# A change to a kernel

A Trainium2 kernel in raw Bass. Each change is traced through the code before it is run; then its result is given, and at the end why.

## The inputs

From the reference program:

~~~python
D_MODEL = 1024
BATCH = 1
SEQ = 256
DEPTH = 2
CTX_LEN = 256
GRID_W = 64
N_MIXERS = 2
FFN_DIM = 2816
N_FOURIER_GROUPS = 4
FOURIER_GROUP_DIM = D_MODEL // N_FOURIER_GROUPS
RET_HEADS = 4
RET_QK_DIM = D_MODEL // RET_HEADS
RET_V_DIM = 2 * D_MODEL // RET_HEADS
RET_QK_TOTAL = RET_HEADS * RET_QK_DIM
RET_V_TOTAL = RET_HEADS * RET_V_DIM
RET_IN_DIM = 2 * RET_QK_TOTAL + 2 * RET_V_TOTAL
RET_CHUNK = 128
ROPE_BASE = 10000.0
N_MOD = 9
NORM_EPS = 1e-6
N_FOURIER_LAYERS = (DEPTH + N_MIXERS - 1) // N_MIXERS
N_RET_LAYERS = DEPTH // N_MIXERS
D_FF = 2816
HG_DK = 128
HG_HEADS = D_MODEL // HG_DK
HG_DV = D_MODEL // HG_HEADS
HG_WK = HG_HEADS * HG_DK
HG_WV = HG_HEADS * HG_DV
HG_CHUNK = 64
ATT_PATTERNS = ((128, 1), (512, 4), (2048, 16))
ATT_GROUPS = 3
ATT_HEADS = 4
ATT_DH = 128
ATT_W = ATT_GROUPS * ATT_HEADS * ATT_DH
ATT_OUT = ATT_HEADS * ATT_DH
ROPE_THETA = 10000.0
EPS = 1e-6
P_IN = sum(SPLIT_SIZES)
_drawn_inputs = setup_inputs
def setup_inputs(seed=0):
    out = dict(first_inputs(seed))
    for name, value in second_inputs(seed + 1).items():
        if name != "x":
            out[name + "_2"] = value
    return out
def setup_inputs(seed=0):
    import zlib
    import numpy as np
    out = dict(_drawn_inputs(seed))
    spreads = {}
    factors = {'ada_b': 2.926,
     'norm_g': 4.055,
     'four_b': 8.0,
     'hgrn_lb_logits_2': 3.436,
     'attn_q_norm_2': 8.0,
     'attn_k_norm_2': 8.0}
    for name, (base, spread) in spreads.items():
        noise = np.random.default_rng([zlib.crc32(name.encode()), seed]).standard_normal(out[name].shape)
        drawn = base * np.exp(spread * noise) if base else spread * noise
        out[name] = __import__('jax').numpy.asarray(drawn.astype(out[name].dtype))
    for name, factor in factors.items():
        out[name] = (out[name] * factor).astype(out[name].dtype)
    return out
~~~

## The kernel

This version passes the check below. Parts that the changes do not touch are left out, as marked.

~~~python
from contextlib import ExitStack
import numpy as np
import concourse.bass as bass
from concourse import mybir
F32 = mybir.dt.float32
F32R = mybir.dt.float32r
I32 = mybir.dt.int32
ALU = mybir.AluOpType
ACT = mybir.ActivationFunctionType
AXX = mybir.AxisListType.X
ds = bass.ds
P = 128
D = 1024
DC = D // P
# ... lines 15 to 56 left out
def build(nc, A, out, stop=None):
# ... lines 58 to 86 left out
    for l in range(DEPTH):
        for j in range(2):
            if j:
                if l == 0:
                    phase("four", DC, DC, columns(A["four_w"][0], 0, DC, 0))
                else:
# ... lines 93 to 98 left out
                    lo, hi = columns(A["ret_w_out"][0], 0, 8, 0, 2), columns(A["ret_w_out"][0], 8, 8, 0, 2)
                    phase("ret_out", 2 * DC, 8, lambda it, s, lo=lo, hi=hi: (hi if s % 2 else lo)(it, s // 2))
            ffn_phases(f"a{l}{j}", A["ffn_w_gate"][l, j], A["ffn_w_up"][l, j], A["ffn_w_down"][l, j])
    for l in range(DEPTH):
# ... lines 103 to 107 left out
        for n, i in (("hi", 2), ("hq", 0), ("hf", 1), ("hg", 3)):
# ... lines 109 to 115 left out
    count = dict(norm=0, ffn=0, t=0, hi=0, lo=0, sq=0, ss=0, src="x_in")
    def norm(T, gain, mod, mode):
        a = dict(n=count["norm"], src=count["src"], T=T, gain=gain, mod=mod, mode=mode, t0=count["t"],
                 hi0=count["hi"], lo0=count["lo"], streams=T // SEQ, sq0=count["sq"],
# ... lines 120 to 127 left out
        if mode != "x":
            count["t"] += DC * a["streams"]
        if mode in ("split", "split2"):
            count["hi"] += DC * a["streams"]
            count["lo"] += DC
# ... lines 133 to 137 left out
    def mixer_order():
        units = [(ph, it, s) for ph, n in (("att_qk", 6), ("att_v", 3), ("hi", 2), ("hq", 2), ("hf", 2), ("hg", 2),
# ... lines 140 to 175 left out
    for l in range(DEPTH):
        T2 = 2 * SEQ if l == 0 else SEQ
        ffn(f"a{l}0", 2 * SEQ, (l, 2), norm(2 * SEQ, None, (l, 0), "split"))
        a = norm(2 * SEQ, None, (l, 1), "plain" if l == 0 else "split")
# ... lines 180 to 199 left out
    with ExitStack() as ctx:
        def sb(name, shape, dt=F32):
            return ctx.enter_context(nc.sbuf_tensor(name, shape, dt))
        def sem(name):
            return ctx.enter_context(nc.semaphore(name))
# ... lines 205 to 245 left out
        t_full = at("t_full", [P, DC, 512], 48)
# ... lines 247 to 253 left out
        four_a = at("four_a", [P, 4, 4, 512], 64)
# ... lines 255 to 281 left out
        g_pr = at("g_pr", [P, HH, SEQ], 68)
        g_g = at("g_g", [P, HH, SEQ], 76)
        a_s = at("a_s", [P, 1152], 84)
        a_pt = at("a_pt", [P, 1152], 89)
        a_sq = [at(f"a_sq{s}", [P, SEQ], 94 + s) for s in range(SLOTS)]
        a_rr = [at(f"a_rr{u}", [P, SEQ], 98 + u) for u in range(2)]
        amask = at("amask", [P, 1152], 110)
        rope2 = at("rope2", [P, 2, SEQ], 115)
        hmask = at("hmask", [P, 8, P], 117, I32)
        g_k = at("g_k", [P, HH, SEQ], 36)
        g_ps = at("g_ps", [P, HH, SEQ], 44)
        g_d = at("g_d", [P, HH, SEQ], 52)
        g_a = [at(f"g_a{j}", [P, 2, 3, P], (84, 87, 90, 32)[j]) for j in range(4)]
        g_rr = at("g_rr", [P, SEQ], 93)
        gates = at("gates", [P, 16, SEQ], 94)
        oa_hi = at("oa_hi", [P, HH, SEQ], 60, F32R)
        oa_lo = at("oa_lo", [P, HH, SEQ], 36, F32R)
        m_hi = at("m_hi", [P, DC, SEQ], 44, F32R)
        m_lo = at("m_lo", [P, DC, SEQ], 52, F32R)
        m_f = [at(f"m_f{p}", [P, SEQ], 84 + p) for p in range(2)]
        m_t = [at(f"m_t{p}", [P, SEQ], 86 + p) for p in range(2)]
        tok_out = at("tok_out", [P, 2, D], 24)
        a_v = [w[:, 0:AG, DC:KMAX, :] for w in w_f32]
        def g_v(t, half):
            return raw[2 * t + half][:, DC:KMAX, :]
        onehot = mod[:].rearrange("p l j k s -> p (l j k s)")[:, 0:2 * P - 1]
        bank = [ctx.enter_context(nc.psum_tensor(f"bank{i}", [P, 512], F32)) for i in range(8)]
        landed = [sem(f"landed{s}") for s in range(SLOTS)]
        hi_done = [sem(f"hi_done{s}") for s in range(SLOTS)]
        lo_done = [sem(f"lo_done{s}") for s in range(SLOTS)]
        mm_done = [sem(f"mm_done{s}") for s in range(SLOTS)]
        bank_free = [sem(f"bank_free{s}") for s in range(SLOTS)]
        h_rounded = [sem(f"h_rounded{p}") for p in range(2)]
        h_done = [sem(f"h_done{p}") for p in range(2)]
        in_sem = sem("in_sem")
        x_landed = sem("x_landed")
        lg_landed = sem("lg_landed")
        trig_landed = sem("trig_landed")
        first_landed = [sem(f"first_landed{i}") for i in range(2 * DC)]
        first_mm = sem("first_mm")
        first_sum = sem("first_sum")
        first_cols = sem("first_cols")
        ada_landed = [sem(f"ada_landed{i}") for i in range(2)]
        ada_used = [sem(f"ada_used{i}") for i in range(2)]
        ada_sum = sem("ada_sum")
        ada_cols = sem("ada_cols")
        tab_sem = sem("tab_sem")
        vec_t = sem("vec_t")
        vec_ready = sem("vec_ready")
        silc = sem("silc")
        x_t = sem("x_t")
        x_in = sem("x_in")
        x_fin = sem("x_fin")
        ss_done = sem("ss_done")
        stat = sem("stat")
        sq_act = sem("sq_act")
        rooted = sem("rooted")
        rstd_done = sem("rstd_done")
        rstd_spread = sem("rstd_spread")
        t_done = sem("t_done")
        xhi = sem("xhi")
        xn = sem("xn")
        plain = sem("plain")
        links = {e: sem(f"link_{e}") for e in ("dve", "act", "pool")}
        f_a, f_ae, f_b, f_hi, f_lo = [sem(f"four_{n}") for n in ("a", "a_sb", "b", "hi", "lo")]
        rt = {k: sem(f"ret_{k}") for k in ("qk", "kctx", "vf", "vt", "v", "dm", "expo", "s", "p", "y", "var", "root",
                                           "yn", "yt", "z", "zlo")}
        att = {k: sem(f"att_{k}") for k in ("vf", "vt", "v", "sq", "ss", "rt", "rr", "sp", "tk", "rope", "s", "mx",
                                            "ex", "p", "pt", "pte", "o", "ohi", "olo")}
        hg = {k: sem(f"hg_{k}") for k in ("d", "mm", "cp", "x", "xe", "o", "oe", "sq", "ss", "rt", "rr", "sp",
                                          "of", "ohi", "olo", "mf", "mhi", "mlo", "zero")}
        onehot_ready = sem("onehot_ready")
        lb_d = sem("lb_d")
        lb_exp = sem("lb_exp")
        out_t = sem("out_t")
        out_ready = sem("out_ready")
        out_sem = sem("out_sem")
        VEC3 = V_KN + 2 * AG - 2 * P
        n_inputs = 1 + 14
        final_second = final_src[0] == "b" or final_src.startswith("wout") or final_src == "x_fin"
        block = ctx.enter_context(nc.Block())
        next_ks = {n: (phases[order[i + 1]]["ks"] if i + 1 < len(order) else None) for i, n in enumerate(order)}
        def chunk_ready(src, k):
            if src in ("x_in", "x_fin"):
                return (x_in if src == "x_in" else x_fin), k + 1
            it, s = divmod(2 * k + 1, SLOTS) if src == "ret_out" else divmod(k, SLOTS)
            return bank_free[s], phases[src]["first"] + it + 2
        def square_tile(a, k):
            return sq_fin[:, k, :] if a["act_from"] == 0 else silu_g[0][:, 0:a["T"]]
        def gu_rounds(f, half):
            return FC // 2 * f + (HALVES[0] // 2 if half else 0)
        class Link:
            def __init__(self, eng, s):
                self.eng, self.s, self.n = eng, s, 0
            def __call__(self, ins):
                self.n += 1
                ins.then_inc(self.s, 1)
                return self.n
            def after(self, n=None):
                self.eng.wait_ge(self.s, self.n if n is None else n)
        def rounds(eng, name, body, unroll=False):
            ph = phases[name]
            n, first = ph["rounds"], ph["first"]
            if unroll or n <= 2:
                for it in range(n - 1):
                    body(it + first, ph["ks"], it)
            else:
                with eng.Fori(0, n - 1) as it:
                    body(it + first, ph["ks"], it)
            body(n - 1 + first, next_ks[name], n - 1)
        def ada_slots(name, lag):
            s0 = SLOTS * phases[name]["first"]
            s1 = s0 + SLOTS * phases[name]["rounds"]
            return {slot + lag: (m, l, j, k) for m, (l, j, k, slot) in enumerate(ada_units) if s0 <= slot + lag < s1}
        def row_ends(name):
            return {g: u for g, u in ada_slots(name, 2).items() if u[3] == DC - 1}
        FIRST_DVE = 5
        first_order = [(1, 0), (0, 0), (1, 1), (0, 1), (1, 2), (0, 2), (1, 3), (0, 3), (1, 4), (0, 4), (1, 5), (1, 6),
                       (1, 7), (0, 5), (0, 6), (0, 7)]
        @block.sync
        def _(sp):
            def row(dst_tile, dst_row, src):
                n = src.shape[0]
                sp.dma_start(rows[dst_row:dst_row + n, dst_tile, :], src).then_inc(in_sem, 16)
            r1 = lambda ap: ap.rearrange("(r p) -> r p", p=P)
            r2 = lambda ap: ap.rearrange("l (r p) -> (l r) p", p=P)
            sp.dma_start(ident[:], const["ident"]).then_inc(in_sem, 16)
            row(0, V_AB0, r1(A["ada_b"][0]))
            row(0, V_NG, A["norm_g"].rearrange("l j (r p) -> (l j r) p", p=P))
            row(0, V_C, r1(A["c"][0]))
            row(1, 0, r1(A["ada_b"][1]))
            row(1, V_CC - P, r1(A["c_ctx"]))
            row(1, V_FIN - P, r1(A["final_g"]))
            row(1, V_FB - P, r1(A["four_b"][0]))
            row(1, V_N1 - P, r2(A["ffn1_norm_2"]))
            row(1, V_NM - P, r2(A["mix_norm_2"]))
            row(2, 0, r2(A["ffn2_norm_2"]))
            row(2, V_LB - 2 * P, r2(A["hgrn_lb_logits_2"]))
            row(2, V_ON - 2 * P, r2(A["hgrn_out_norm_2"]))
            row(2, V_QN - 2 * P, A["attn_q_norm_2"].rearrange("l g p -> (l g) p"))
            row(2, V_KN - 2 * P, A["attn_k_norm_2"].rearrange("l g p -> (l g) p"))
            sp.dma_start(lg[:], A["ret_decay"].rearrange("a b h -> a (b h)").to_broadcast([P, 8])).then_inc(lg_landed, 16)
            for i, src in enumerate((A["x"][0], A["ctx"][0])):
                sp.dma_start(tok_in[:, 2 * i:2 * i + 2, :],
                             src.rearrange("(t p) d -> p t d", p=P)).then_inc(x_landed, 16)
            for j, k in first_order:
                sp.dma_start(ada_first[DC * j + k][:], ada_source(0, j, k)).then_inc(first_landed[DC * j + k], 16)
            def load(name):
                ph = phases[name]
                extra = ada_slots(name, 6)
                def iteration(it):
# ... lines 433 to 460 left out
        def _(pe):
            def block_mm(s, k, ks, T, hi, lo):
                o = bank[s][:, 0:T]
                pe.matmul(o, whi[s][:, k, :], hi, start=(k == 0), stop=False)
                pe.matmul(o, whi[s][:, k, :], lo, start=False, stop=False)
                return pe.matmul(o, wlo[s][:, k, :], hi, start=False, stop=(k == ks - 1))
# ... lines 467 to 518 left out
            def pair(hi, lo, T):
                return lambda s, k: (hi[:, k, 0:T], lo[:, k, 0:T])
            def normed(a):
                hi, lo = (xn2_hi, xn2_lo) if a["mode"] == "split2" else (xn_hi, xn_lo)
                return pair(hi, lo, a["T"]), (lambda k: [(xn, a["lo0"] + k + 1)])
# ... lines 524 to 531 left out
                    pe.wait_ge(x_in, k - 3)
                for t in range(4):
                    mm = pe.transpose(bank[4 + k % 4][:, t * P:(t + 1) * P], tok_in[:, t, k * P:(k + 1) * P], ident[:])
                mm.then_inc(x_t, 1)
            def root_sum(a):
                tiles = a["T"] // P
                if a["act_from"]:
                    pe.wait_ge(ss_done, a["ss"] + 1)
                pe.wait_ge(sq_act, a["sq0"] + DC - a["act_from"])
                parts = ([sumsq] if a["act_from"] else []) + [square_tile(a, k) for k in range(a["act_from"], DC)]
                for c in range(tiles):
                    for n, part in enumerate(parts):
                        mm = pe.matmul(bank[4][:, c:c + 1], part[:, c * P:(c + 1) * P], ones[:, 0:1], start=(n == 0),
                                       stop=(n == len(parts) - 1))
                mm.then_inc(stat, 1)
            def root_spread(a):
                pe.wait_ge(rstd_done, a["n"] + 1)
                for c in range(a["T"] // P):
                    mm = pe.matmul(bank[7][:, c * P:(c + 1) * P], rstd[:, c:c + 1].to_broadcast([P, P]), ident[:],
                                   start=True, stop=True)
                mm.then_inc(rstd_spread, 1)
            def do_first(a):
                pe.wait_ge(silc, 1)
                for j, k in first_order:
                    if j == 0 and k < FIRST_DVE:
                        continue
                    pe.wait_ge(first_landed[DC * j + k], 16)
                    for half in range(2):
                        mm = pe.matmul(bank[2 * j + half][0:2, :], sil_c[:, k, :],
                                       ada_first[DC * j + k][:, half * 512:(half + 1) * 512],
                                       start=(k == (0 if j else FIRST_DVE)), stop=(k == DC - 1))
                        if k == DC - 1:
                            mm.then_inc(first_mm, 1)
                root_sum(a)
                root_spread(a)
                for j in (1, 0):
                    pe.wait_ge(bank_free[2 * j], 1)
                    pe.wait_ge(bank_free[2 * j + 1], 1)
                    if j == 0:
                        pe.wait_ge(first_sum, 2)
                    for c in range(DC):
                        i = 2 * (DC * j + c)
                        pe.matmul(bank[5][:, i:i + 2], ada_rows[j][0:2, c * P:(c + 1) * P], ident[0:2, 0:2], start=True,
                                  stop=(j == 1))
                        if j == 0:
                            for st in range(2):
                                mm = pe.matmul(bank[5][:, i + st:i + st + 1], ada_acc[st][:, c * P:(c + 1) * P],
                                               ones[:, 0:1], start=False, stop=(st == 1))
                mm.then_inc(first_cols, 1)
            def do_norm(a):
                if a["n"]:
                    root_sum(a)
                    root_spread(a)
            def do_ffn(a):
                hi, lo = (h2_hi, h2_lo) if a["mod"] is None else (h_hi, h_lo)
                moving, ready = normed(a["norm"])
                for half in range(2):
                    linear(f"{a['tag']}gu{half}", moving, a["T"], ready if half == 0 else None,
                           a["T"] == 2 * SEQ and a["norm"]["n"] > 0)
                    q0 = gu_rounds(a["f"], half)
                    linear(f"{a['tag']}dn{half}", pair(hi, lo, a["T"]), a["T"],
# ... lines 593 to 602 stand in the diff
                            mm = pe.matmul(bank[4 + i % 4][:], t_full[:, 2 * g + c, m * P:(m + 1) * P],
                                           dft[:, c, 0:512], start=(c == 0), stop=(c == 1))
                        mm.then_inc(f_a, 1)
                pe.wait_ge(f_ae, 16)
                for j in range(16):
                    g, lc, st = j // 4, j // 2 % 2, j % 2
                    if j >= 4:
                        pe.wait_ge(f_lo, j - 3)
                    n = 0
                    for c in range(2):
                        for part in range(2):
                            mm = pe.matmul(bank[4 + j % 4][:, 0:SEQ],
                                           four_a[:, 2 * st + c, g, part * SEQ + lc * P:part * SEQ + (lc + 1) * P],
                                           dft[:, c, 512 * part:512 * part + SEQ], start=(n == 0), stop=(n == 3))
                            n += 1
                    mm.then_inc(f_b, 1)
                linear("four", pair(xn_hi, xn_lo, 512), 512, lambda k: [(f_lo, 2 * k + 2)])
            def do_retention(a):
                _, ready = normed(a["norm"])
                for h in range(RH):
                    def tok(s):
                        return SEQ if s < 2 else 512
                    linear(f"ret_qk{h}", lambda s, k: (xn_hi[:, k, 0:tok(s)], xn_lo[:, k, 0:tok(s)]), tok,
                           ready if h == 0 else None, True)
                    linear(f"ret_v{h}", pair(xn_hi, xn_lo, 512), 512)
                    pe.wait_ge(rt["vf"], 4 * (h + 1))
                    for t in range(4):
                        if h:
                            if t < 2:
                                pe.wait_ge(rt["yn"], 2 * h)
                            else:
                                pe.wait_ge(rt["z"], 2 * h)
                        for e in range(4):
                            mm = pe.transpose(bank[4 + t][:, e * P:(e + 1) * P], r_vf[:, e, t * P:(t + 1) * P], ident[:])
                        mm.then_inc(rt["vt"], 1)
                    linear(f"ret_g{h}", pair(xn_hi, xn_lo, SEQ), SEQ)
                    pe.wait_ge(rt["qk"], 2 * (h + 1))
                    pe.wait_ge(rt["kctx"], 2 * (h + 1))
                    pe.wait_ge(rt["v"], 4 * (h + 1))
                    for j in range(4):
                        for c in range(2):
                            mm = pe.matmul(bank[4 + j][:, 0:SEQ], r_k[:, c, j * P:(j + 1) * P], r_q[:, c, :],
                                           start=(c == 0), stop=(c == 1))
                        mm.then_inc(rt["s"], 1)
                    pe.wait_ge(rt["p"], 4 * (h + 1))
                    for i in range(2):
                        for j in range(4):
                            mm = pe.matmul(bank[4 + i][:], r_p[:, j, i * P:(i + 1) * P], r_v[:, j, :],
                                           start=(j == 0), stop=(j == 3))
                        mm.then_inc(rt["y"], 1)
                    pe.wait_ge(rt["yn"], 2 * (h + 1))
                    for b in range(2):
                        for e in range(2):
                            for i in range(2):
                                mm = pe.transpose(bank[6 + b][:, e * SEQ + i * P:e * SEQ + (i + 1) * P],
                                                  r_yn[:, i, (2 * b + e) * P:(2 * b + e + 1) * P], ident[:])
                        mm.then_inc(rt["yt"], 1)
                pe.wait_ge(rt["zlo"], RH)
                linear("ret_out", lambda s, k: (z_hi[:, 8 * (s % 2) + k, :], z_lo[:, 8 * (s % 2) + k, :]), SEQ)
            def do_mixer(a):
                l = a["l"]
                moving, ready = normed(a["norm"])
                attended = pair(ob_hi, ob_lo, SEQ)
                def unit(ph, it, s):
                    name = f"{ph}{l}"
                    p = phases[name]
                    if name == f"att_qk{l}" and it == 0:
                        if s == 0:
# ... lines 671 to 792 left out
                def hspread(_):
                    pe.wait_ge(hg["rr"], l + 1)
                    for j in range(4):
                        row_spread(2 * j, 4 + (j + 1) % 4, 0, g_rr[:])
                        row_spread(2 * j + 1, 4 + (j + 1) % 4, 1, g_rr[:]).then_inc(hg["sp"], 1)
                steps_ = dict(unit=unit, sum=sum_, spread=spread, turn=turn, scores=scores, turn_probs=turn_probs,
                              attend=attend, pairs=pairs, cross=cross, values=values, hsum=hsum, hspread=hspread)
                for kind, *args in mixer_order():
                    if kind in steps_:
                        steps_[kind](*args)
                linear(f"br_a{l}", pair(oa_hi, oa_lo, SEQ), SEQ, lambda k: [(hg["olo"], 4 * l + k // 2 + 1)])
                linear(f"wout{l}", pair(m_hi, m_lo, SEQ), SEQ, lambda k: [(hg["mlo"], DC * l + k + 1)])
            do = dict(first=do_first, norm=do_norm, ffn=do_ffn, fourier=do_fourier,
                      retention=do_retention, mixer=do_mixer)
            for kind, a in steps:
                do[kind](a)
            xo = x2 if final_second else x
            for k in range(DC):
                pe.wait_ge(*chunk_ready(final_src, k))
            for t in range(2):
                for k in range(DC):
                    mm = pe.transpose(bank[4 + 2 * t + k // 4][:, (k % 4) * P:(k % 4 + 1) * P],
                                      xo[:, k, t * P:(t + 1) * P], ident[:])
                    if k % 4 == 3:
                        mm.then_inc(out_t, 1)
        @block.scalar
        def _(act):
            link = Link(act, links["act"])
            def split_hi(s, r, ks):
                if ks is None:
                    return
                act.wait_ge(landed[s], 16 * (r + 1))
                act.copy(whi[s][:, 0:ks, :], raw[s][:, 0:ks, :]).then_inc(hi_done[s], 1)
            def stream(name, evacuate=None):
                def body(r, ahead, it):
                    for s in range(SLOTS):
                        act.wait_ge(mm_done[s], r + 1)
                        if evacuate is not None:
                            evacuate(it, s, r)
                        split_hi(s, r + 1, ahead)
                rounds(act, name, body)
            act.wait_ge(vec_ready, 1)
            act.activation(sil_c[:, :, 0], vec[:, V_C:V_C + DC], ACT.Silu)
            act.activation(sil_c[:, :, 1], vec[:, V_CC:V_CC + DC], ACT.Silu).then_inc(silc, 1)
            def lower_bounds():
                act.wait_ge(lb_d, 1)
                act.activation(lbt[:, 1:3, :], lbt[:, 1:3, :], ACT.Exp).then_inc(lb_exp, 1)
            def do_first(a):
                for n, i in enumerate((2, 3, 0, 1)):
                    act.wait_ge(first_mm, n + 1)
                    act.copy(ada_rows[i // 2][0:2, (i % 2) * 512:(i % 2 + 1) * 512],
                             bank[i][0:2, :]).then_inc(bank_free[i], 1)
                    if n == 1:
                        for s in range(SLOTS):
                            split_hi(s, 0, DC)
                        take_root(a)
            def take_root(a):
                T, xt = a["T"], (x2 if a["mode"] == "split2" else x)
                for k in range(a["act_from"], DC):
                    act.wait_ge(*chunk_ready(a["src"], k))
                    act.activation(square_tile(a, k), xt[:, k, 0:T], ACT.Square).then_inc(sq_act, 1)
                act.wait_ge(stat, a["n"] + 1)
                act.activation(rstd[:, 0:T // P], bank[4][:, 0:T // P], ACT.Sqrt, scale=1.0 / D, bias=eps[:])\
                    .then_inc(rooted, 1)
            def do_norm(a):
                if a["n"]:
                    take_root(a)
                if a["mode"] == "x":
                    return
                n = a["t0"]
                for k in range(DC):
                    for st in range(a["streams"]):
                        n += 1
                        act.wait_ge(t_done, n)
                        c = slice(st * SEQ, (st + 1) * SEQ)
                        if a["mode"] == "split2":
                            act.copy(xn2_hi[:, k, :], t2_full[:, k, :]).then_inc(xhi, 1)
                            continue
                        l, j = a["mod"]
                        shift = mod[:, l, 3 * j, k, st:st + 1]
                        if a["mode"] == "plain":
                            act.activation(t_full[:, k, c], t_full[:, k, c], ACT.Identity, bias=shift).then_inc(plain, 1)
                        else:
                            act.activation(xn_hi[:, k, c], t_full[:, k, c], ACT.Identity, bias=shift).then_inc(xhi, 1)
            def do_ffn(a):
                T = a["T"]
                for half in range(2):
                    q0, r0 = gu_rounds(a["f"], half), phases[f"{a['tag']}gu{half}"]["first"]
                    def gate(it, s, r):
                        if s % 2 == 0:
                            act.wait_ge(h_done[s // 2], it + (q0 + 1))
                            act.activation(silu_g[s // 2][:, 0:T], bank[s][:, 0:T], ACT.Silu).then_inc(bank_free[s], 1)
                    stream(f"{a['tag']}gu{half}", gate)
                    if a["f"] == 0 and half == 0:
                        lower_bounds()
                    stream(f"{a['tag']}dn{half}")
# ... lines 889 to 895 stand in the diff
                    act.copy(xn_hi[:, k, st * SEQ:(st + 1) * SEQ], bank[4 + j % 4][:, 0:SEQ]).then_inc(f_hi, 1)
                stream("four")
            def do_retention(a):
                for h in range(RH):
                    act.wait_ge(rt["dm"], h + 1)
                    lf, lbk, nlb = lg[:, h:h + 1], lg[:, 4 + h:5 + h], lgb[:, 0, h:h + 1]
                    act.activation(r_m[:, 0:2, :], r_m[:, 0:2, :], ACT.Exp, scale=lf)
                    act.activation(r_p[:, 0:2, :], r_p[:, 0:2, :], ACT.Exp, scale=nlb)
                    for c in range(2):
                        act.activation(r_m[:, 2 + c, :], dist[:], ACT.Exp, scale=lf, bias=lgb[:, 1 + c, h:h + 1])
                        e = act.activation(r_p[:, 2 + c, :], dist[:], ACT.Exp, scale=nlb, bias=lgb[:, 3 + c, h:h + 1])
                    e.then_inc(rt["expo"], 1)
                    def context_keys(it, s, r):
                        if s >= 2:
                            act.copy(r_k[:, s - 2, SEQ:512], bank[s][:, SEQ:512]).then_inc(rt["kctx"], 1)
                    stream(f"ret_qk{h}", context_keys)
                    def values(it, s, r):
                        if h and s == 0:
                            act.wait_ge(rt["yt"], 2 * h)
                            act.wait_ge(rt["zlo"], h)
                        act.copy(r_vf[:, s, :], bank[s][:]).then_inc(rt["vf"], 1)
                        act.wait_ge(rt["vf"], 4 * h + s + 1)
                        act.nop().then_inc(bank_free[s], 1)
                    stream(f"ret_v{h}", values)
                    def gate(it, s, r):
                        if h and s == 0:
                            act.wait_ge(rt["z"], 2 * h)
                        act.activation(r_g[:, s, :], bank[s][:, 0:SEQ], ACT.Silu).then_inc(bank_free[s], 1)
                    stream(f"ret_g{h}", gate)
                    act.wait_ge(rt["var"], h + 1)
                    act.activation(rroot[:], mv[:, :, 1], ACT.Sqrt, bias=eps[:]).then_inc(rt["root"], 1)
                stream("ret_out")
            def do_mixer(a):
                l = a["l"]
                def take(dst, func):
                    def evacuate(s, k, r):
                        act.activation(dst[:, k, :], bank[s][:, 0:SEQ], func).then_inc(bank_free[s], 1)
                    return evacuate
                def take_qk(s, c, r):
                    if 24 * l + c >= SLOTS:
                        act.wait_ge(att["ss"], 24 * l + c - SLOTS + 1)
                    act.activation(a_sq[s][:], bank[s][:, 0:SEQ], ACT.Square).then_inc(att["sq"], 1)
                    act.copy(a_qk[:, c, :], bank[s][:, 0:SEQ]).then_inc(bank_free[s], 1)
                def take_values(n0):
                    def evacuate(s, c, r):
                        n = 5 * l + n0 + c // SLOTS
                        if s == 0 and n:
                            act.wait_ge(att["vt"], 2 * n)
                        act.copy(vfm[:, s, :], bank[s][:, 0:SEQ]).then_inc(att["vf"], 1)
                        act.wait_ge(att["vf"], 4 * n + s + 1)
                        act.nop().then_inc(bank_free[s], 1)
                    return evacuate
                takes = dict(att_qk=take_qk, att_v=take_values(0), hi=take_values(3), hq=take(g_q, ACT.Silu),
                             hf=take(g_pr, ACT.Sigmoid), hg=take(g_g, ACT.Silu), gates=take(gates, ACT.Sigmoid))
                def unit(ph, it, s):
                    p = phases[f"{ph}{l}"]
                    r = p["first"] + it
                    act.wait_ge(mm_done[s], r + 1)
                    if ph in takes:
                        takes[ph](s, SLOTS * it + s, r)
                    split_hi(s, r + 1, p["ks"] if it + 1 < p["rounds"] else next_ks[p["name"]])
# ... lines 957 to 966 left out
                def attended(hh):
                    act.wait_ge(att["o"], AH * l + hh + 1)
                    act.copy(ob_hi[:, hh, :], bank[7][:, 0:SEQ]).then_inc(att["ohi"], 1)
                def cross_out(_):
                    for j in range(4):
                        act.wait_ge(hg["x"], 2 * l + j // 2 + 1)
                        act.copy(g_a[j][:, :, 1, :], bank[4 + j // 2][:].rearrange("p (h t) -> p h t", h=4)
# ... lines 974 to 982 left out
                def hout(_):
                    for j in range(4):
                        act.wait_ge(hg["of"], 4 * l + j + 1)
                        act.copy(oa_hi[:, 2 * j:2 * j + 2, :], g_d[:, 2 * j:2 * j + 2, :]).then_inc(hg["ohi"], 1)
# ... lines 987 to 992 left out
                for it in range(p["rounds"]):
                    r = p["first"] + it
                    for s in range(SLOTS):
# ... lines 996 to 999 left out
                        act.copy(m_hi[:, k, :], m_f[k % 2][:]).then_inc(hg["mhi"], 1)
# ... lines 1001 to 1006 left out
        def _(dve):
# ... lines 1008 to 1107 left out
                dve.wait_ge(rooted, a["n"] + 1)
                dve.reciprocal(rstd[:, 0:tiles], rstd[:, 0:tiles]).then_inc(rstd_done, 1)
            def do_norm(a):
                T, xt = a["T"], (x2 if a["mode"] == "split2" else x)
                if a["n"]:
                    take_root(a)
                dve.wait_ge(rstd_spread, a["n"] + 1)
                root = bank[7]
                if a["mode"] == "x":
                    for k in range(DC):
                        if k:
                            dve.wait_ge(x_fin, k)
                        stt(x2[:, k, :], x[:, k, 0:SEQ], vec[:, a["gain"] + k:a["gain"] + k + 1], root[:, 0:SEQ],
                            ALU.mult, ALU.mult).then_inc(x_fin, 1)
                    return
                t, hi, lo = (t2_full, xn2_hi, xn2_lo) if a["mode"] == "split2" else (t_full, xn_hi, xn_lo)
                def low(k):
                    for st in range(a["streams"]):
                        c = slice(st * SEQ, (st + 1) * SEQ)
                        dve.wait_ge(xhi, a["hi0"] + a["streams"] * k + st + 1)
                        if a["mode"] == "split2":
                            i = tt(lo[:, k, c], t[:, k, c], hi[:, k, c].bitcast(F32), ALU.subtract)
                        else:
                            l, j = a["mod"]
                            i = stt(lo[:, k, c], t[:, k, c], mod[:, l, 3 * j, k, st:st + 1], hi[:, k, c].bitcast(F32),
                                    ALU.add, ALU.subtract)
                    i.then_inc(xn, 1)
                for k in range(DC):
                    for st in range(a["streams"]):
                        c = slice(st * SEQ, (st + 1) * SEQ)
                        if a["mod"] is None:
                            g = vec[:, a["gain"] + k:a["gain"] + k + 1]
                        else:
                            l, j = a["mod"]
                            g = mod[:, l, 3 * j + 1, k, st:st + 1]
                        stt(t[:, k, c], xt[:, k, c], g, root[:, c], ALU.mult, ALU.mult).then_inc(t_done, 1)
                    if k and a["mode"] != "plain":
                        low(k - 1)
                if a["mode"] != "plain":
                    low(DC - 1)
            def residual(xt, s, k, T, gate):
                for st in range(T // SEQ):
                    c = slice(st * SEQ, (st + 1) * SEQ)
                    g = gate(k, st)
                    i = stt(xt[:, k, c], bank[s][:, c], g, xt[:, k, c], ALU.mult, ALU.add)
                i.then_inc(bank_free[s], 1)
            def do_ffn(a):
                T = a["T"]
                for half in range(2):
                    def times_up(it, s, r):
                        if s % 2:
                            p = s // 2
                            dve.wait_ge(bank_free[s - 1], r + 2)
                            tt(silu_g[p][:, 0:T], silu_g[p][:, 0:T], bank[s][:, 0:T], ALU.mult).then_inc(bank_free[s], 1)
                    stream(f"{a['tag']}gu{half}", times_up)
                    if a["f"] == 0 and half == 0:
                        lower_bounds()
                    if a["mod"] is None:
                        xt, gate = x2, lambda k, st: 0.5
                    else:
                        l, j = a["mod"]
                        xt, gate = x, lambda k, st: mod[:, l, j, k, st:st + 1]
                    stream(f"{a['tag']}dn{half}", lambda it, s, r: residual(xt, s, SLOTS * it + s, T, gate), True)
            def do_fourier(a):
                for j in range(16):
                    dve.wait_ge(f_hi, j + 1)
                    k, c = j // 2, slice((j % 2) * SEQ, (j % 2 + 1) * SEQ)
                    tt(xn_lo[:, k, c], bank[4 + j % 4][:, 0:SEQ], xn_hi[:, k, c].bitcast(F32),
                       ALU.subtract).then_inc(f_lo, 1)
                def add(it, s, r):
                    k = SLOTS * it + s
                    for st in range(2):
                        c = slice(st * SEQ, (st + 1) * SEQ)
                        link(tsc(t_full[:, k, c], bank[s][:, c], vec[:, V_FB + k:V_FB + k + 1], mod[:, 0, 5, k, st:st + 1],
                                 ALU.add, ALU.mult))
                    link.after()
                    tt(x[:, k, :], x[:, k, :], t_full[:, k, :], ALU.add).then_inc(bank_free[s], 1)
                stream("four", add, True)
            def do_retention(a):
                cos, sin = rope1[:, 0, :], rope1[:, 1, :]
                for h in range(RH):
                    if h:
                        dve.wait_ge(rt["y"], 2 * h)
                    for c in range(2):
                        tsc(r_m[:, c, :], dist[:], -float(P * c), 0.0, ALU.add, ALU.max)
                        i = tsc(r_p[:, c, :], dist[:], -float(P * c), 0.0, ALU.add, ALU.min)
                    i.then_inc(rt["dm"], 1)
                    def rope(it, s, r):
                        if s % 2 == 0:
                            return
                        dst = (r_q if s == 1 else r_k)
                        b0, b1 = bank[s - 1][:, 0:SEQ], bank[s][:, 0:SEQ]
                        if 2 * h + s // 2:
                            dve.wait_ge(rt["qk"], 2 * h + s // 2)
                        if s == 3:
                            dve.wait_ge(rt["kctx"], 2 * (h + 1))
                        tt(r_t[:, 0, :], b0, cos, ALU.mult)
                        tt(r_t[:, 1, :], b1, sin, ALU.mult)
                        tt(r_t[:, 2, :], b1, cos, ALU.mult).then_inc(bank_free[s], 1)
                        tt(r_t[:, 3, :], b0, sin, ALU.mult).then_inc(bank_free[s - 1], 1)
                        dve.wait_ge(bank_free[s - 1], r + 2)
                        tt(dst[:, 0, 0:SEQ], r_t[:, 0, :], r_t[:, 1, :], ALU.subtract)
                        tt(dst[:, 1, 0:SEQ], r_t[:, 2, :], r_t[:, 3, :], ALU.add).then_inc(rt["qk"], 1)
                    stream(f"ret_qk{h}", rope, True)
                    dve.wait_ge(rt["expo"], h + 1)
                    for c in range(2):
                        stt(r_m[:, c, :], dist[:], float(P * c), r_m[:, c, :], ALU.is_ge, ALU.mult)
                        i = stt(r_p[:, c, :], dist[:], float(P * c), r_p[:, c, :], ALU.is_le, ALU.mult)
                    link(i)
                    link.after()
                    link(tt(r_m[:], r_m[:], r_p[:], ALU.add))
                    stream(f"ret_v{h}", None, True)
                    for t in range(4):
                        dve.wait_ge(rt["vt"], 4 * h + t + 1)
                        dve.tensor_copy(r_v[:, t, :], bank[4 + t][:]).then_inc(rt["v"], 1)
                    stream(f"ret_g{h}", None, True)
                    link.after()
                    for j in range(4):
                        dve.wait_ge(rt["s"], 4 * h + j + 1)
                        stt(r_p[:, j, :], bank[4 + j][:, 0:SEQ], 1.0 / 16.0, r_m[:, j, :], ALU.mult,
                            ALU.mult).then_inc(rt["p"], 1)
                    for i in range(2):
                        dve.wait_ge(rt["y"], 2 * h + i + 1)
                        link(dve.bn_stats(stats[:, i, :], bank[4 + i][:]))
                    link.after()
                    dve.bn_aggr(mv[:, 0, :], stats[:, 0, :])
                    dve.bn_aggr(mv[:, 1, :], stats[:, 1, :]).then_inc(rt["var"], 1)
                    dve.wait_ge(rt["root"], h + 1)
# ... lines 1236 to 1426 left out
        def _(pool):
# ... lines 1428 to 1433 left out
            def do_norm(a):
                T, xt = a["T"], (x2 if a["mode"] == "split2" else x)
# ... lines 1436 to 1451 left out
            def do_ffn(a):
                T = a["T"]
                hi, lo = (h2_hi, h2_lo) if a["mod"] is None else (h_hi, h_lo)
# ... lines 1455 to 1459 left out
                for half in range(2):
                    ph = phases[f"{a['tag']}gu{half}"]
                    q0 = gu_rounds(a["f"], half)
                    with pool.Fori(0, ph["rounds"]) as it:
                        for p in range(2):
                            pool.wait_ge(bank_free[2 * p + 1], it + (ph["first"] + 2))
                            full = silu_g[p][:, 0:T].unsqueeze(1)
                            pool.tensor_copy(hi[:, ds(2 * it + p, 1), 0:T], full).then_inc(h_rounded[p], 1)
                            pool.wait_ge(h_rounded[p], it + (q0 + 1))
                            tt(lo[:, ds(2 * it + p, 1), 0:T], full, hi[:, ds(2 * it + p, 1), 0:T].bitcast(F32),
# ... lines 1470 to 1504 left out
def program(nc, shapes, stop=None):
    A = {n: nc.dram_tensor(f"in_{n}", shapes[n], F32, kind="ExternalInput").ap() for n in _INS}
# ... lines 1507 to 1516 left out
~~~

## The check

Each version is built for the chip and then run in the instruction-level simulator with its race detector on. The run must end, and the outputs must be finite and agree with the reference within bounds. A version can fail by a data race, a semaphore race, a deadlock, NaN or inf, wrong values, a read of memory that it has not written, or a refusal by the build. The simulator fills memory that was never written with NaN and refuses most reads of bytes that still belong to an earlier tile.

## Change 1, to the kernel above

~~~diff
--- before.py
+++ after.py
@@ -593,10 +593,10 @@
                            lambda k: [(h_done[k % 2], q0 + k // 2 + 2)])
             def do_fourier(a):
                 pe.wait_ge(trig_landed, 48)
-                pe.wait_ge(plain, 2 * DC)
-                for m in range(4):
-                    for g in range(4):
-                        i = 4 * m + g
+                for g in range(4):
+                    pe.wait_ge(plain, 4 * (g + 1))
+                    for m in range(4):
+                        i = 4 * g + m
                         if i >= 4:
                             pe.wait_ge(f_ae, i - 3)
                         for c in range(2):
@@ -889,7 +889,7 @@
             def do_fourier(a):
                 for i in range(16):
                     act.wait_ge(f_a, i + 1)
-                    act.copy(four_a[:, i // 4, i % 4, :], bank[4 + i % 4][:]).then_inc(f_ae, 1)
+                    act.copy(four_a[:, i % 4, i // 4, :], bank[4 + i % 4][:]).then_inc(f_ae, 1)
                 for j in range(16):
                     act.wait_ge(f_b, j + 1)
                     k, st = j // 2, j % 2
~~~

### Trace

1. The hunks, in order.
   - PE, `do_fourier`: `pe.wait_ge(plain, 2 * DC)` becomes `pe.wait_ge(plain, 4 * (g + 1))` inside a loop that now has `g` outside and `m` inside. The index becomes `i = 4 * g + m`. It touches `plain`, `f_ae`, `f_a`, `t_full`, `dft` and banks 4 to 7.
   - ACT, `do_fourier`: the copy target becomes `four_a[:, i % 4, i // 4, :]`, still reading `bank[4 + i % 4]` and incrementing `f_ae`.

2. Does the ACT index match the PE order? At i=0, PE has g=0, m=0, and ACT writes `four_a[:, 0, 0]`. At i=6, g=1, m=2, bank 6, and ACT writes `four_a[:, 2, 1]`. At i=15, g=3, m=3, bank 7, and ACT writes `four_a[:, 3, 3]`. The later reader uses `four_a[:, 2 * st + c, g, ...]`, which is token tile first and group second. The layout is unchanged.

3. Does `plain` at 4(g+1) cover the operand `t_full[:, 2 * g + c, m * P:(m + 1) * P]`? ACT increments it in the order k outer, st inner, with `streams` = 512/256 = 2. After 4 increments chunks 0 and 1 hold both streams; after 8, chunks 2 and 3; after 16, chunks 6 and 7. Group g reads chunks 2g and 2g+1. Each increment rides on the ACT instruction that adds the shift, so the operand data is final. The only `plain`-mode norm printed is the one for layer 0, so the count starts at zero there. This closes on `.then_inc(plain, 1)`.

4. Are banks reused in order inside the stage? For i >= 4, `pe.wait_ge(f_ae, i - 3)`: i=4 waits 1, the copy out of bank 4; i=7 waits 4, the copy out of bank 7; i=15 waits 12, the copy of i=11 out of bank 7. These close. For i=0..3 there is no wait except `trig_landed` and `plain >= 4`. What do banks 4 to 7 hold at that moment?

5. Bank 4 first. `root_sum` fills it and ACT reads it with Sqrt, incrementing `rooted`. DVE waits for `rooted` and then increments `rstd_done`, and PE itself waits for that in `root_spread`. The reader of bank 4 has therefore finished. The printed lines show no reader of banks 5 and 6 in this norm.

6. Bank 7. `root_spread` writes `bank[7][:, c * P:(c + 1) * P]` for c=0..3, all 512 columns. DVE's `do_norm` sets `root = bank[7]` and, for every k in 0..7 and st in 0..1, runs `stt(t[:, k, c], xt[:, k, c], g, root[:, c], ALU.mult, ALU.mult).then_inc(t_done, 1)`. That is sixteen reads of bank 7, the last at k=7, st=1. Before the change PE waited for `plain` at 16; each ACT increment follows `act.wait_ge(t_done, n)`, with n counted on from this norm's `t0`, so 16 implied that all sixteen DVE reads were complete.

7. After the change, `plain >= 4` implies only `t_done >= 4`, counted within this norm, that is, k=0 and 1. PE then runs i=0, 1, 2 into banks 4, 5, 6 and i=3 into bank 7 with `start=(c == 0)`, overwriting all 512 columns. Does anything else order i=3 after the DVE reads at k=2..7? `trig_landed` counts DMAs. The `f_ae` wait begins at i=4. In `do_norm` PE's own waits end with `root_spread`, before DVE's reads begin. No line closes it: the twelve later DVE reads of bank 7 are unordered with the matmuls of i=3.

8. Could DVE always be ahead in practice? In `plain` mode DVE does not call `low`, so it runs its sixteen instructions without waiting for ACT. Timing may let it lead, but that is not an ordering. The Trainium skill's PSUM page says that a TensorE write and a VectorE read in the same bank and quadrant at once raise a collision and can return wrong data. An overwrite that arrives before k=7 would also replace the spread rstd with Fourier sums.

9. Remaining places. ACT begins its `four_a` copies only after its own `do_norm` loop, which waits for `t_done` through the sixteenth of this norm, so `four_a` writes come no earlier relative to the norm. There is no cycle: PE at i=4 waits for ACT, which waits for DVE, which does not wait for PE's Fourier matmuls. The second stage still waits `f_ae` 16 before touching the banks. The shapes and operands are the old ones.

10. Forecast: the index swap and data waits hold, but the early start removes the only ordering between DVE's reads of `root` in bank 7 and PE's i=3 write. That missing order exists on every schedule, so the race detector should report a PSUM race first; wrong values are possible only on some timings.

Verdict before the run: it fails with a data race (chance of passing: 5 in 100).

### Result

The version failed with a data race.

~~~text
PsumBankConflict: PSUM bank conflict (core 0): PE WRITE(bank7) and the earlier DVE READ(bank7) both use PSUM bank 7, partitions 0-31, and nothing orders them: the earlier instruction is DVE instruction #310 and engine PE is only synchronized with DVE instructions through #298.
Prior Instruction I-25128 : DVE TensorScalarPtr out=[dt.float32@t_full_58_set+3840:[[4096, 128], [1, 256]]] in=[dt.float32@x_53_set+3840:[[4096, 128], [1, 256]], dt.float32@mod_set+79:[[288, 128], [1, 1]], dt.float32@bank7_set+256:[[512, 128], [1, 256]]] op0=AluOpType.mult reverse0=False op1=AluOpType.mult reverse1=False apply_transpose=False is_tensor_scalar_addr=False is_scalar_tensor_tensor=True is_tensor_tensor_scan=False negate_second_output=False  update:S[t_done]++1
Current Instruction I-4760 :  PE Matmult out=[dt.float32@bank7_set:[[512, 128], [1, 512]]] in=[dt.float32@dft_84_set:[[1536, 128], [1, 512]], dt.float32@t_full_58_set+384:[[4096, 128], [1, 128]]] start_tensor_calc=True stop_tensor_calc=False tile_size=(128, 128) tile_position=(0, 0) 
~~~

## Trying a fix

Step 7 found this fault: DVE #310 is one of the late `stt` reads of `root`, and PE, synchronized only through #298, starts i=3 on bank 7. The repair waits for `plain` at 16 there; i=0 to 2 use banks 4 to 6 and stay early.

~~~diff
--- before.py
+++ after.py
@@ -598,4 +598,6 @@
                     for m in range(4):
                         i = 4 * g + m
+                        if i == 3:
+                            pe.wait_ge(plain, 2 * DC)
                         if i >= 4:
                             pe.wait_ge(f_ae, i - 3)
~~~

ACT's sixteenth `plain` follows its wait for the sixteenth `t_done` of this norm, so all DVE reads of bank 7 precede i=3. ACT needs nothing from these matmuls to reach 16, so no cycle arises. Later waits are already met, and `plain` rises on ACT alone, in order. The remaining risk is a left-out reader of banks 5 or 6 within the norm, or one hidden behind the first report; both look unlikely. Chance of passing: 93 in 100.

The patched version passed the check.

The run confirms that i=3 now follows all sixteen reads of `root`; the patched version was not run on a chip. The patch cures the fault and keeps i=0 to 2 early, giving up only i=3: from i=4 the `f_ae` wait already follows ACT's sixteenth `plain`. The bank choice `bank[4 + i % 4]` is another place to mend, with its readers and waits. The try rests on left-out lines for banks 5 and 6.

## Why change 1 failed

The deciding rule, from the message, is that accesses by two engines to the same 32-partition quadrant of one PSUM bank need an order. Before the change, `pe.wait_ge(plain, 2 * DC)` gave it, through ACT's `act.wait_ge(t_done, n)`. A chip would be harmed if i=3 reached bank 7 before the last read of `root` had ended, by a collision or by overwriting `root`; that timing was not run.

The trace in hindsight. The forecast was right, with the right cause. Step 7 decided it: "`plain >= 4` implies only `t_done >= 4`", counted within this norm, and no other line orders i=3 after the later reads. The result settles step 8's doubt: the detector asks for an order, whichever engine leads in time. Step 5, on banks 5 and 6, rested on the printed lines alone, with parts of the DVE code left out; the patched version still starts early in those banks and passed. Step 9 holds and explains why the wait at i=3 adds no order for i=4 and later: ACT's `four_a` copies, which i=4 and later wait for, come after its whole norm loop.

To carry over. When a wait on a producer's count is lowered so that a matmul stage can start early, check what else the full count ordered, in particular another engine's remaining reads of the PSUM banks the stage overwrites.
